# A change to a kernel

A Trainium2 kernel in raw Bass. Each change is traced through the code before it is run; then its result is given, and at the end why.

## The inputs

From the reference program:

~~~python
D_MODEL = 1024
BATCH = 1
SEQ = 256
DEPTH = 1
DEC_BATCH = 8
DEC_SEQ = 8
PAST_LEN = 2048
PAGE_SIZE = 128
H_A = 4
DK_A = 128
DV_A = 128
W_A = H_A * DV_A
CONV_W = 4
CONV_DIM = 2 * H_A * DK_A + W_A
GDN_CHUNK = 64
H_B = 4
DK_B = 64
DV_B = 128
W_B = H_B * DV_B
GK_RANK = 16
GLA_GATE_NORM = 16.0
GLA_CHUNK = 16
N_EXPERTS = 32
TOP_K = 4
D_FF = 1024
SWIGLU_LIMIT = 7.0
SWIGLU_ALPHA = 1.702
MOE_BLOCK = 128
RMS_EPS = 1e-6
IN_SIZES = (CONV_DIM, W_A, H_A, H_A, H_B * DK_B, H_B * DK_B, W_B, W_B, GK_RANK, D_MODEL, D_MODEL)
IN_DIM = sum(IN_SIZES)
kernel_name = "hybrid_gdn_gla_moe_step"
_drawn_inputs = setup_inputs
def setup_inputs(seed: int = 0) -> dict:
    key = jax.random.key(seed)
    ks = jax.random.split(key, 32)
    f32 = jnp.float32
    def nrm(k, shape, scale):
        return jax.random.normal(k, shape, f32) * scale
    L = DEPTH
    dt = jnp.exp(jax.random.uniform(ks[9], (L, H_A), f32, math.log(1e-3), math.log(1e-1)))
    return {
        "x_prompt": nrm(ks[0], (BATCH, SEQ, D_MODEL), 1.0),
        "x_sample": nrm(ks[1], (DEC_BATCH, DEC_SEQ, D_MODEL), 1.0),
        "state_gdn": nrm(ks[2], (L, DEC_BATCH, H_A, DK_A, DV_A), 0.5),
        "state_gdn_conv": nrm(ks[3], (L, DEC_BATCH, CONV_W - 1, CONV_DIM), 1.0),
        "state_gla": nrm(ks[4], (L, DEC_BATCH, H_B, DK_B, DV_B), 0.5),
        "norm1_w": 1.0 + nrm(ks[5], (L, D_MODEL), 0.02),
        "w_in": nrm(ks[6], (L, D_MODEL, IN_DIM), D_MODEL ** -0.5),
        "conv_w": nrm(ks[7], (L, CONV_W, CONV_DIM), CONV_W ** -0.5),
        "a_log": jnp.log(jax.random.uniform(ks[8], (L, H_A), f32, 1.0, 16.0)),
        "dt_bias": dt + jnp.log(-jnp.expm1(-dt)),
        "gdn_norm_w": 1.0 + nrm(ks[10], (L, DV_A), 0.02),
        "gla_gk_up": nrm(ks[11], (L, GK_RANK, H_B * DK_B), GK_RANK ** -0.5),
        "gla_gk_b": nrm(ks[12], (L, H_B * DK_B), 0.01),
        "gla_norm_w": 1.0 + nrm(ks[13], (L, DV_B), 0.02),
        "w_up_a": nrm(ks[14], (L, W_A, D_MODEL), W_A ** -0.5),
        "w_up_b": nrm(ks[15], (L, W_B, D_MODEL), W_B ** -0.5),
        "w_o": nrm(ks[16], (L, D_MODEL, D_MODEL), D_MODEL ** -0.5),
        "norm2_w": 1.0 + nrm(ks[17], (L, D_MODEL), 0.02),
        "w_router": nrm(ks[18], (L, D_MODEL, N_EXPERTS), D_MODEL ** -0.5),
        "b_router": nrm(ks[19], (L, N_EXPERTS), 0.01),
        "w_gate_up": nrm(ks[20], (L, N_EXPERTS, D_MODEL, 2 * D_FF), D_MODEL ** -0.5),
        "b_gate_up": nrm(ks[21], (L, N_EXPERTS, 2 * D_FF), 0.01),
        "w_down": nrm(ks[22], (L, N_EXPERTS, D_FF, D_MODEL), D_FF ** -0.5),
        "b_down": nrm(ks[23], (L, N_EXPERTS, D_MODEL), 0.01),
        "norm_f_w": 1.0 + nrm(ks[24], (D_MODEL,), 0.02),
    }
def setup_inputs(seed=0):
    import zlib
    import numpy as np
    out = dict(_drawn_inputs(seed))
    spreads = {}
    factors = {'gla_gk_b': 8.0, 'b_gate_up': 8.0, 'b_down': 8.0, 'norm_f_w': 2.849}
    for name, (base, spread) in spreads.items():
        noise = np.random.default_rng([zlib.crc32(name.encode()), seed]).standard_normal(out[name].shape)
        drawn = base * np.exp(spread * noise) if base else spread * noise
        out[name] = jnp.asarray(drawn.astype(out[name].dtype))
    for name, factor in factors.items():
        out[name] = (out[name] * factor).astype(out[name].dtype)
    return out
~~~

## The kernel

This version passes the check below. Parts that the changes do not touch are left out, as marked.

~~~python
from contextlib import ExitStack
import concourse.bass as bass
from concourse import mybir
F32 = mybir.dt.float32
U32 = mybir.dt.uint32
I32 = mybir.dt.int32
ALU = mybir.AluOpType
ACT = mybir.ActivationFunctionType
AX_X = mybir.AxisListType.X
D = 1024
KD = D // 128
HEADS = 4
# ... lines 13 to 16 left out
PROMPT, BATCHES, STEPS = 256, 8, 8
TOK = PROMPT + BATCHES * STEPS
TILE_N = [128, 128, 64]
TILE_0 = [0, 128, 256]
RANK = 16
# ... lines 22 to 29 left out
CATN = 3 + PROMPT + BATCHES * (3 + STEPS)
CATS = 3 + PROMPT
# ... lines 32 to 34 left out
RING = 12
MIX = 5
MIX_PANELS = 26
WO = 4
RING_USES = [-(-(MIX_PANELS - c) // MIX) if c < MIX else (1 if c < MIX + WO else 0) for c in range(RING)]
LEVELS = [1, 2, 4, 8, 16, 32, 64]
def levels_of(s):
    return LEVELS if s < 2 else LEVELS[:3]
def psum_order():
# ... lines 44 to 50 stand in the diff
        o += [f"L{lv}{s}{r}" for s in range(3 if lv == 0 else 2) for r in range(2)] + fill[lv]
    o += [f"gT{s}" for s in range(3)]
    for h in range(HEADS):
        o += [f"gB{h}", f"bB{h}", f"g{h}"]
        if h < 3:
            o += [f"ob{h}0", f"ob{h}1"] + ([f"gs{h}"] if h < 2 else [])
    o += [f"kT{s}" for s in range(3)] + [f"om{h}" for h in range(HEADS)]
    for s in range(3):
        o += [f"A{s}", f"Q{s}"]
# ... lines 60 to 67 left out
    o += ["rt0", "ga0", "v0", "gb0", "o0", "s0", "ga1", "ks1", "gb1", "rt1", "ga2", "v1", "gb2", "o1", "s1", "ks2",
          "rt2", "v2", "o2", "ga3"] + [f"on{h}" for h in range(HEADS)] + ["gb3"]
    for m in range(KD):
        if m < HEADS:
            o += [f"ss{m}0", f"ss{m}1", f"gss{m}0", f"gss{m}1"]
# ... lines 73 to 79 stand in the diff
def build(nc, x_prompt, x_sample, state_gdn, state_gdn_conv, state_gla, norm1_w, w_in, conv_w, a_log, dt_bias,
          gdn_norm_w, gla_gk_up, gla_gk_b, gla_norm_w, w_up_a, w_up_b, w_o, norm2_w, w_router, b_router,
          w_gate_up, b_gate_up, w_down, b_down, norm_f_w, y_prompt, y_sample, gdn_p, conv_p, gla_p, gdn_s,
          conv_s, gla_s):
    with ExitStack() as ctx:
        def sb(name, shape, dt=F32):
            return ctx.enter_context(nc.sbuf_tensor(name, shape, dt))
        def sem(name):
            return ctx.enter_context(nc.semaphore(name))
        def flat(t, a, shape):
            n = 1
            for k in shape:
                n *= k
            v = t[:, a:a + n]
            if len(shape) == 1:
                return v
            names = "abcd"[:len(shape)]
            return v.rearrange("p (" + " ".join(names) + ") -> p " + " ".join(names),
                               **dict(zip(names[1:], shape[1:])))
        ring = sb("ring", [128, RING * 2048])
        def slot(i):
            return ring[:, i * 2048:(i + 1) * 2048]
        ATg = flat(ring, MIX * 2048, (3, HEADS, 128))
        W0 = (MIX + 1) * 2048
        AT = flat(ring, W0, (3, HEADS, 128))
        attnT = flat(ring, W0 + 1536, (3, HEADS, 128))
        kbqg = flat(ring, W0 + 3072, (2, HEADS, TOK))
        W1 = W0 + 3072 + 2560
        cat = flat(ring, W1, (QT, CATN))
        T_ = flat(ring, W1, (3, HEADS, 128))
        TT = flat(ring, W1 + 1536, (3, HEADS, 128))
        X1 = flat(ring, W1 + 3072, (3, HEADS, 128))
        LT = flat(ring, W1 + 4608, (3, HEADS, 128))
        assert W1 + 6144 + 512 <= RING * 2048
        eq = flat(ring, W1 + 4608, (2, TOK))
        ek = flat(ring, W1 + 5248, (2, TOK))
        qt = flat(ring, W0 + 3072, (2, 2, TOK))
        kt = flat(ring, W0 + 4352, (2, 2, TOK))
# ... lines 118 to 120 left out
        x_tm = flat(xbuf, 0, (3, D))
# ... lines 122 to 125 left out
        hTb = sb("hTb", [128, KD * TOK])
        hT = flat(hTb, 0, (KD, TOK))
        h2b = sb("h2b", [128, QT * TOK])
        qkv = flat(h2b, 0, (QT, TOK))
        merged = flat(ring, (MIX + WO) * 2048, (KD, TOK))
        gate_b23 = flat(ring, W1 + 3072, (2, TOK))
        zgb = sb("zgb", [128, 8 * TOK])
        zg = flat(zgb, 0, (8, TOK))
        cst_rows = zgb[0:24, 0:QKV]
# ... lines 135 to 138 left out
        vTM = sb("vTM", [128, 3, 512])
        oAb = sb("oAb", [128, HEADS * TOK])
        oBb = sb("oBb", [128, HEADS * TOK])
        oA = flat(oAb, 0, (HEADS, TOK))
# ... lines 143 to 150 left out
        kdG.append(flat(ring, MIX * 2048 + 1536, (2, 128)))
# ... lines 152 to 154 left out
        tails = flat(ring, W0 + 768, (QT, 27))
        rows = sb("rows", [64, 128])
        cols = sb("cols", [128, 64])
        Lp = flat(ring, W0 + 1152, (2, 128))
# ... lines 159 to 164 stand in the diff
        absu = sb("absu", [128, 3, HEADS])
        soft = sb("soft", [128, 3, HEADS])
        beta = sb("beta", [128, 3, HEADS])
        g_tm = sb("g_tm", [128, 3, HEADS])
# ... lines 169 to 174 left out
        rs = sb("rs", [128, 8])
# ... lines 176 to 186 left out
        wr = sb("wr", [128, KD, EXPERTS])
        brt = sb("brt", [128, EXPERTS])
        ident = sb("ident", [128, 128])
        ones = sb("ones", [128, 128])
        triu = sb("triu", [128, 128])
        blk = flat(ring, W0 + 1536, (6, 128))
        lvm_hi = sb("lvm_hi", [128, 3, 128])
        lvm_lo = flat(ring, W1 + 6144, (4, 128))
# ... lines 195 to 200 left out
        eps = sb("eps", [128, 1])
        iota = sb("iota", [128, SLOTS])
        bank = [ctx.enter_context(nc.psum_tensor(f"bank{i}", [128, 512], F32)) for i in range(8)]
        xTe = flat(zgb, 0, (KD, 2 * SLOTS))
        pre = flat(zgb, 1024, (2, 512))
        y_sl = flat(hTb, 0, (D,))
# ... lines 207 to 209 left out
        hm = [flat(zgb, 2048, (4, 2, SLOTS)), flat(cv[:, :, :].rearrange("p a b -> p (a b)"), 0, (4, 2, SLOTS))]
# ... lines 211 to 214 left out
        vflat = vTM[:, :, :].rearrange("p a b -> p (a b)")
        slot_all = flat(vflat, 0, (3, NCOL))
        gate_all = flat(vflat, 3 * NCOL, (3, NCOL))
        h2 = flat(h2b, 0, (3, D))
# ... lines 219 to 230 stand in the diff
        rs_ready, xs_ready = sem("rs_ready"), sem("xs_ready")
# ... lines 232 to 237 stand in the diff
        lt_ready, t2t_ready, inv_ready = sem("lt_ready"), sem("t2t_ready"), sem("inv_ready")
        rt_ready, vm_ready, st_ready = sem("rt_ready"), sem("vm_ready"), sem("st_ready")
        osq_ready, onr_ready, gn_ready, o_ready = sem("osq_ready"), sem("onr_ready"), sem("gn_ready"), sem("o_ready")
        la_act, la_ready, lev_sub, lev_exp, lev_ready = (sem(n) for n in (
# ... lines 242 to 249 stand in the diff
        m_act, m_dve = sem("moe_act_chain"), sem("moe_dve_chain")
        xg_done, yt_done, t_full, gtr_done = sem("xg_done"), sem("yt_done"), sem("t_full"), sem("gtr_done")
        pre_done = sem("pre_done")
        acc_done, p_ready, gm_ready, hm_ready, sg_ready, pre_sig = (sem(n) for n in (
# ... lines 254 to 260 left out
        def full(eng, name):
            b, u = PSUM_USE[name]
            eng.wait_ge(pfull[b], u + 1)
            return bank[b]
        def freed(eng, name):
            b, u = PSUM_USE[name]
            eng.wait_ge(pfree[b], u + 1)
        def chain(eng, own):
            count = {}
            def step(ins, signal=None):
                s = signal or own
                count[s.name] = count.get(s.name, 0) + 1
                ins.then_inc(s, 1)
                eng.wait_ge(s, count[s.name])
            def free(ins, name):
                b, u = PSUM_USE[name]
                ins.then_inc(pfree[b], 1)
                eng.wait_ge(pfree[b], u + 1)
            return step, free
        def p3(bk, a, b):
            return bk[:, 0:a * b].rearrange("p (a b) -> p a b", b=b)
# ... lines 282 to 290 left out
        last_use = [f"qkv{2 * i + 1}" for i in range(6)] + ["qb1", "kb1", "z1", "z3", "vb2", "vb2", "g1", "g3"]
# ... lines 292 to 295 left out
        P_QB, P_KB, P_Z, P_VB, P_GB, P_M = 6, 7, 8, 10, 12, 14
        def expert_chunk(e, c):
            if c < 8:
                return w_gate_up[0][e, 128 * c:128 * c + 128, :] if isinstance(e, int) else \
                    w_gate_up[0][bass.ds(e, 1), 128 * c:128 * c + 128, :].rearrange("e p n -> p (e n)")
            r = 256 * (c - 8)
            if isinstance(e, int):
                return w_down[0][e, r:r + 256, :].rearrange("(k p) n -> p k n", p=128)
            return w_down[0][bass.ds(e, 1), r:r + 256, :].rearrange("e (k p) n -> p (e k) n", p=128)
        def chunk_dst(c):
            return slot(c) if c < 8 else slot(c).rearrange("p (k n) -> p k n", k=2)
# ... lines 307 to 314 stand in the diff
            sp.dma_start(rows[57:58, :], gla_norm_w).then_inc(s_rows, 16)
            sp.dma_start(rows[58:60, :], gla_gk_b[0].rearrange("(k p) -> k p", p=128)).then_inc(s_rows, 16)
            sp.dma_start(cst_rows, state_gdn_conv[0].rearrange("b w c -> (b w) c")).then_inc(s_rows, 16)
            for i in range(MIX):
                n = panels[i].shape[1]
                sp.dma_start(slot(i).rearrange("p (k n) -> p k n", k=n), panels[i]).then_inc(wfull[i], 16)
                if i == 0:
                    sp.dma_start(w_small[:, :, 0:8], win(C_AB, 8)).then_inc(s_small, 16)
                    sp.dma_start(w_small[:, :, 8:24], win(C_LR, 16)).then_inc(s_small, 16)
                    sp.dma_start(gk_up[:, :], gla_gk_up[0]).then_inc(s_small, 16)
                    sp.dma_start(hb[:, 0:4], dt_bias.to_broadcast([128, 4])).then_inc(s_misc, 16)
                    sp.dma_start(hb[:, 4:8], a_log.to_broadcast([128, 4])).then_inc(s_misc, 16)
            sp.dma_start(Sg[:, :, :], state_gdn[0].rearrange("b h d e -> d (b h) e")).then_inc(s_state, 16)
            sp.dma_start(Sl[:, :, :], state_gla[0].rearrange("b h d e -> (b h d) e")
                         .rearrange("(n p) e -> p n e", p=128)).then_inc(s_state, 16)
            sp.dma_start(wr[:, :, :], w_router[0].rearrange("(k p) e -> p k e", p=128)).then_inc(s_misc, 16)
            sp.dma_start(brt[:, :], b_router.to_broadcast([128, EXPERTS])).then_inc(s_misc, 16)
            for i in range(MIX, MIX_PANELS):
                full(sp, last_use[i - MIX])
                n = panels[i].shape[1]
                sp.dma_start(slot(i % MIX).rearrange("p (k n) -> p k n", k=n), panels[i]).then_inc(wfull[i % MIX], 16)
                if i == P_M + 8:
                    sp.wait_ge(o_ready, 2)
                    full(sp, f"gss{HEADS - 1}1")
                    for k in range(WO):
                        src = w_o[0][256 * k:256 * k + 256, :].rearrange("(k p) n -> p k n", p=128)
                        sp.dma_start(slot(MIX + k).rearrange("p (k n) -> p k n", k=2), src).then_inc(wfull[MIX + k], 16)
            for i in range(MIX_PANELS - MIX, MIX_PANELS):
# ... lines 343 to 349 stand in the diff
                for c in range(RING):
                    sp.wait_ge(wfree[c], e)
                    sp.dma_start(chunk_dst(c), expert_chunk(e_mod, c)).then_inc(wfull[c], 16)
            with sp.Fori(1, EXPERTS) as e:
                load_expert(e, e)
            sp.wait_ge(cnt_ready, 1)
# ... lines 356 to 359 left out
            for s in range(2):
                sp.wait_ge(fin_dve, s + 1)
                sp.dma_start(y_prompt[0, 128 * s:128 * s + 128, :], x_tm[:, s, :]).then_inc(y_out, 16)
            sp.wait_ge(fin_dve, 3)
            sp.dma_start(y_sample.rearrange("b t d -> (b t) d"), x_tm[0:64, 2, :]).then_inc(y_out, 16)
# ... lines 365 to 367 left out
        def _(pool):
# ... lines 369 to 372 left out
            step(pool.memset(eps[:, :], EPS), consts)
            step(pool.memset(ident[:, :], 0.0))
            select(ident[:, :], ident[:, :], [[-1, 128]], 0, 1, ALU.not_equal, 1.0)
# ... lines 376 to 384 left out
            for i in range(7):
                big = blk[:, i, :] if i < 6 else ones[:, :]
                small = blk[:, i - 1, :] if i > 0 else ident[:, :]
# ... lines 388 to 407 left out
            pool.dma_start(x_tm[:, 0:2, :], x_prompt[0].rearrange("(s p) d -> p s d", p=128)).then_inc(s_x2, 16)
            pool.dma_start(x_tm[0:64, 2, :], x_sample.rearrange("b t d -> (b t) d")).then_inc(s_x2, 16)
# ... lines 410 to 418 left out
            pool.dma_start(oAb[:, 0:D], norm2_w.to_broadcast([128, D])).then_inc(s_late, 16)
            pool.dma_start(oBb[:, 0:D], norm_f_w.rearrange("(a d) -> a d", a=1).to_broadcast([128, D])).then_inc(s_late, 16)
# ... lines 421 to 424 left out
        def _(pe):
            seen = []
            def take(name):
                assert psum_order()[len(seen)] == name, (name, psum_order()[len(seen)])
                seen.append(name)
                b, u = PSUM_USE[name]
                if u:
                    pe.wait_ge(pfree[b], u)
                return bank[b]
            def done(ins, name):
                ins.then_inc(pfull[PSUM_USE[name][0]], 1)
            def panel(i, k):
                return slot(i % MIX).rearrange("p (k n) -> p k n", k=k)
            def panel_in(i):
                pe.wait_ge(wfull[i % MIX], 16 * (i // MIX + 1))
            def fm(name, i, c0, rhs, kk=KD, m=128, k_of=None):
                o = take(name)
                w = panel(i, kk)
# ... lines 443 to 446 left out
            pe.wait_ge(s_rows, 16 * 6)
            o = take("cols")
            done(pe.transpose(o[:, 0:60], rows[0:60, :], ident[0:60, 0:60]), "cols")
            o = take("cst")
            for t in range(QT):
                mm = pe.transpose(o[:, 24 * t:24 * t + 24], cst_rows[:, 128 * t:128 * t + 128], ident[0:24, 0:24])
            done(mm, "cst")
            for s in range(3):
                n = TILE_N[s]
                pe.wait_ge(xs_ready, s + 1)
                for f in range(2):
                    o = take(f"xT{s}{f}")
                    for k in range(4):
                        mm = pe.transpose(o[:, 128 * k:128 * k + n], x_tm[0:n, s, 512 * f + 128 * k:512 * f + 128 * k + 128],
                                          ident[0:n, 0:n])
                    done(mm, f"xT{s}{f}")
            freed(pe, "xT21")
            for t in range(QT):
                panel_in(t // 2)
                done(fm(f"qkv{t}", t // 2, 128 * (t % 2), hT), f"qkv{t}")
            pe.wait_ge(s_small, 48)
            o = take("ab")
# ... lines 469 to 481 stand in the diff
                src = (oA if t < 4 else oB)[:, t % 4, :]
                done(pe.matmul(o[:, 0:TOK], ones[:, :], src, start=True, stop=True), f"nrm{t}")
# ... lines 484 to 501 stand in the diff
            freed(pe, "lr")
            for t in range(2):
                o = take(f"gk{t}")
                done(pe.matmul(o[:, 0:TOK], gk_up[:, 128 * t:128 * t + 128], lrT[:, :], start=True, stop=True), f"gk{t}")
# ... lines 506 to 508 left out
            for t in range(2):
                done(fm(f"kb{t}", P_KB, 128 * t, hT), f"kb{t}")
            for t in range(3):
                z(t)
            def gla_level(lv):
                pe.wait_ge(lev_ready, lv + 1)
                for s in range(3 if lv == 0 else 2):
                    n, a = TILE_N[s], TILE_0[s]
                    for r in range(2):
                        o = p3(take(f"L{lv}{s}{r}"), 2, 128)
# ... lines 519 to 525 left out
            o = take("gc")
            for s in range(3):
# ... lines 528 to 530 left out
                lhs = ones[0:n, 0:n] if s < 2 else b8[0:n, 0:n]
                mm = pe.matmul(o[0:n, 8 * s + 4:8 * s + 8], lhs, g_tm[0:n, s, :], start=True, stop=True)
# ... lines 533 to 535 left out
            vb(0)
            pe.wait_ge(tails_ready, 1)
            for g in range(3):
                o = take(f"tail{g}")
# ... lines 540 to 582 left out
            pe.wait_ge(s_state, 32)
# ... lines 584 to 746 left out
            pe.wait_ge(mrg_ready, KD)
            for i in range(WO):
                pe.wait_ge(wfull[MIX + i], 16)
            def wo(s, f):
                n, a = TILE_N[s], TILE_0[s]
                o = take(f"wo{s}{f}")
                for k in range(KD):
                    c = D * (k % 2) + 512 * f
                    mm = pe.matmul(o[0:n, :], merged[:, k, a:a + n], slot(MIX + k // 2)[:, c:c + 512],
                                   start=(k == 0), stop=(k == KD - 1))
                done(mm, f"wo{s}{f}")
            def turn_h2(s):
                n = TILE_N[s]
                pe.wait_ge(h2_ready, s + 1)
                for f in range(2):
                    o = p3(take(f"hT{s}{f}"), 4, 128)
                    for k in range(4):
                        mm = pe.transpose(o[:, k, 0:n], h2[0:n, s, 512 * f + 128 * k:512 * f + 128 * k + 128],
                                          ident[0:n, 0:n])
                    done(mm, f"hT{s}{f}")
            def logits(s):
                n, a = TILE_N[s], TILE_0[s]
                freed(pe, f"hT{s}1")
                freed(pe, f"hT{s}0")
                o = take(f"lg{s}")
                for k in range(KD):
                    mm = pe.matmul(o[0:n, 0:EXPERTS], hT[:, k, a:a + n], wr[:, k, :], start=(k == 0), stop=(k == KD - 1))
                done(mm, f"lg{s}")
            wo(0, 0)
            wo(0, 1)
            pe.wait_ge(s_late, 64)
            o = take("bgu")
            for g in range(4):
                mm = pe.transpose(o[:, 128 * g:128 * g + 128], Sg[:, 8 + g, :], ident[:, :])
            done(mm, "bgu")
            wo(1, 0)
            turn_h2(0)
# ... lines 784 to 792 stand in the diff
            pe.wait_ge(mask_ready, 3)
            for s in range(3):
                n = TILE_N[s]
                o = take(f"sl{s}")
# ... lines 797 to 799 left out
            o = take("cnt")
# ... lines 801 to 803 left out
            def gather(fs=(0, 1)):
                for f in fs:
                    o = p3(bank[7 - f], 4, 2 * SLOTS)
# ... lines 807 to 812 left out
            def turn_gates():
                for s in range(3):
                    n, a = TILE_N[s], TILE_0[s]
                    mm = pe.transpose(bank[7][:, a:a + n], Gsel[0:n, s, :], ident[0:n, 0:n])
                mm.then_inc(m_full[7], 1)
            def scatter(j0, acc0):
                for j in range(j0, j0 + 3):
                    s, f = j // 2, j % 2
                    n, a = TILE_N[s], TILE_0[s]
                    if j >= 2:
# ... lines 823 to 832 stand in the diff
                    for q in range(2):
                        mm = halves(bank[PRE[q]], xTe[:, c, SLOTS * x:SLOTS * x + SLOTS],
                                    slot(c)[:, FF * q:FF * q + FF], c == 0, c == KD - 1)
                    mm.then_inc(wfree[c], 1)
            def turn_pre():
                for q in range(2):
                    for j in range(4):
                        mm = pe.transpose(bank[FMB[q]][:, 128 * j:128 * j + 128], pre[:, q, 128 * j:128 * j + 128],
                                          ident[:, :])
                mm.then_inc(t_full, 1)
            def down(x, e):
                for c in range(KD, RING):
                    pe.wait_ge(wfull[c], e * 16 + 16 * (1 + RING_USES[c]))
                    for i in range(2):
                        k = 2 * (c - KD) + i
                        mm = halves(bank[DN[x]], hm[x][:, k % 4, k // 4, :], slot(c)[:, D * i:D * i + D], k == 0,
# ... lines 849 to 854 left out
            pe.wait_ge(gate_ready, 3)
            o = take("wT")
            for s in range(3):
                n, a = TILE_N[s], TILE_0[s]
                mm = pe.transpose(o[0:EXPERTS, a:a + n], gate_all[0:n, s, 0:EXPERTS], ident[0:n, 0:n])
# ... lines 860 to 863 left out
            pe.wait_ge(cnt_ready, 1)
# ... lines 865 to 898 left out
        def rms_act(step, src, n, acc, signal, scratch):
            step(nc.scalar.activation(scratch, src, ACT.Square, accum_out=ss[0:n, acc:acc + 1]))
            step(nc.scalar.activation(rs[0:n, acc:acc + 1], ss[0:n, acc:acc + 1], ACT.Sqrt, scale=1.0 / D,
                                      bias=eps[0:n, :]), signal)
        @block.scalar
        def _(act):
            step, free = chain(act, act_c)
            A = nc.scalar.activation
            def inv_roots(names, dst, width, signal):
                for i, name in enumerate(names):
                    o = full(act, name)
                    free(A(dst[:, i, :], o[:, 0:TOK], ACT.Ln, scale=1.0 / width, bias=eps[:, :]), name)
# ... lines 911 to 919 stand in the diff
                step(A(qkv[:, t, 0:PROMPT], cv[:, t % 2, 0:PROMPT], ACT.Silu))
                v = cv[:, t % 2, CATS:CATN].rearrange("p (b w) -> p b w", w=3 + STEPS)[:, :, 0:STEPS]
                step(A(qkv[:, t, PROMPT:TOK].rearrange("p (b w) -> p b w", w=STEPS), v, ACT.Silu), silu_done)
                if t < 8:
                    step(A((oA if t < 4 else oB)[:, t % 4, :], qkv[:, t, :], ACT.Square), sq_ready)
            for t in range(QT):
                o = full(act, f"qkv{t}")
                step(nc.scalar.copy(cat[:, t, 3:CATS], o[:, 0:PROMPT]))
                v = cat[:, t, CATS:CATN].rearrange("p (b w) -> p b w", w=3 + STEPS)[:, :, 3:]
                free(nc.scalar.copy(v, o[:, PROMPT:TOK].rearrange("p (b w) -> p b w", w=STEPS)), f"qkv{t}")
                if t >= 2:
# ... lines 931 to 939 stand in the diff
            freed(act, "cols")
            for t in range(2):
                o = full(act, f"gk{t}")
                free(A(G3[:, t, :], o[:, 0:TOK], ACT.Identity, bias=cols[:, 58 + t:59 + t]), f"gk{t}")
            step(A(ek[:, :, :], G3[:, :, :], ACT.Abs))
            step(A(ek[:, :, :], ek[:, :, :], ACT.Exp, scale=-1.0))
            step(A(ek[:, :, :], ek[:, :, :], ACT.Ln, bias=ones[:, 0:1]), la_act)
            act.wait_ge(ab_mid, 1)
            step(A(soft[:, :, :], absu[:, :, :], ACT.Exp, scale=-1.0))
            step(A(soft[:, :, :], soft[:, :, :], ACT.Ln, bias=ones[:, 0:1]))
            step(A(beta[:, :, :], ab[:, :, 4:8], ACT.Exp, scale=-1.0))
            act.wait_ge(s_misc, 64)
            step(A(hb[:, 4:8], hb[:, 4:8], ACT.Exp), ab_exp)
            inv_roots([f"nrm{t}" for t in range(4, 8)], oB, 1.0, nrm_ready)
            for t in range(2):
                o = full(act, f"kb{t}")
                free(nc.scalar.copy(kb3[:, t, :], o[:, 0:TOK]), f"kb{t}")
            def level_exp(lv):
                w = TOK if lv in (0, 4) else PROMPT
                act.wait_ge(lev_sub, lv + 1)
                step(A(eq[:, :, 0:w], (G3 if lv == 4 else eq)[:, :, 0:w], ACT.Exp))
                step(A(ek[:, :, 0:w], ek[:, :, 0:w], ACT.Exp), lev_exp)
            def silu_z(t):
                o = full(act, f"z{t}")
                free(A(zg[:, t, :], o[:, 0:TOK], ACT.Silu), f"z{t}")
# ... lines 965 to 971 stand in the diff
            level_exp(1)
            freed(act, "gc")
            step(A(kdf[:, :, :], kdf[:, :, :], ACT.Exp))
            step(A(glp[:, :, :], glp[:, :, :], ACT.Exp), kdf_ready)
# ... lines 976 to 978 left out
            for g in range(3):
                o = full(act, f"tail{g}")
                free(nc.scalar.copy(tail_tm[0:27, 512 * g:512 * g + 512], o[0:27, :]), f"tail{g}")
# ... lines 982 to 985 left out
            for s in range(3):
                n = TILE_N[s]
                o = full(act, f"gT{s}")
                free(nc.scalar.copy(kdG[s][0:n, :], o[0:n, 0:256]), f"gT{s}")
            oB_r = oB.rearrange("p (a r) t -> p r a t", r=2)
            for h in range(HEADS):
                o = full(act, f"gB{h}")
                for s in range(3):
                    n, a = TILE_N[s], TILE_0[s]
                    step(A(attnT[0:n, s, h, 0:n], o[0:n, a:a + n], ACT.Exp, bias=gneg[0:n, s, h:h + 1]))
                free(A(kbqg[:, 0, h, :], o[:, 0:TOK], ACT.Exp), f"gB{h}")
                o = full(act, f"g{h}")
                free(A(zg[:, 4 + h, :], o[:, 0:TOK], ACT.Silu), f"g{h}")
                if h == 0:
                    act.wait_ge(qk_ready, 8)
                if h < 3:
                    n, a = TILE_N[h], TILE_0[h]
                    for r in range(2):
                        o = p3(full(act, f"ob{h}{r}"), 2, 128)
                        free(nc.scalar.copy(oB_r[:, r, :, a:a + n], o[:, :, 0:n]), f"ob{h}{r}")
                if h == 0:
                    o = p3(full(act, "gs0"), 2, 256)
                    step(nc.scalar.copy(Slp[0:64, :, :], o[0:64, :, 0:128]))
# ... lines 1009 to 1012 left out
            def evac(name, dst, n, w=128):
                o = p3(full(act, name), HEADS, 128)
                free(nc.scalar.copy(dst, o[0:n, :, 0:w]), name)
# ... lines 1016 to 1023 left out
            def sigmoid_gate(nm, m):
                o = full(act, f"{nm}{m}")
                free(A((gate_a if nm == "ga" else gate_b)[m % 4], o[:, 0:TOK], ACT.Sigmoid), f"{nm}{m}")
            fills = [[("ga", 0), ("gb", 0)], [("ga", 2), ("gb", 2)], None]
            act.wait_ge(gn_ready, HEADS)
            for s in range(3):
                n, a = TILE_N[s], TILE_0[s]
# ... lines 1031 to 1036 left out
                if s < 2:
                    evac(f"o{s}", oA[:, :, a:a + n], 128, n)
# ... lines 1039 to 1042 left out
            freed(act, "o2")
            for h in range(HEADS):
                step(A(osq[:, h, :], oA[:, h, :], ACT.Square), osq_ready)
            sigmoid_gate("ga", 3)
            inv_roots([f"on{h}" for h in range(HEADS)], osq, DV, onr_ready)
            sigmoid_gate("gb", 3)
            for m in range(4, KD):
                act.wait_ge(mrg_ready, m - 3)
                sigmoid_gate("ga", m)
# ... lines 1052 to 1059 stand in the diff
                for f in range(2):
                    o = p3(full(act, f"hT{s}{f}"), 4, 128)
                    free(nc.scalar.copy(hT[:, 4 * f:4 * f + 4, a:a + n], o[:, :, 0:n]), f"hT{s}{f}")
            def route_weights(s):
                n = TILE_N[s]
                act.wait_ge(route_max, s + 1)
                step(A(rg4[0:n, s, :], rt8[0:n, s, 0:TOP], ACT.Exp, bias=rneg[0:n, s, 0:1],
                       accum_out=rneg[0:n, s, 1:2]), route_exp)
            norm2(0)
            o = full(act, "bgu")
            free(nc.scalar.copy(bcol[:, :], o[:, :]), "bgu")
# ... lines 1071 to 1076 stand in the diff
            take_h2(2)
            act.wait_ge(gtr_done, 1)
            step(nc.scalar.copy(y_sl[0:EXPERTS, :], bdn), yt_done)
            route_weights(2)
            def link(ins, s, value):
                ins.then_inc(s, 1)
                act.wait_ge(s, value)
            def take_tokens(f, value, done):
                b = 7 - f
                act.wait_ge(m_full[b], value)
                link(nc.scalar.copy(xTe[:, 4 * f:4 * f + 4, :], p3(bank[b], 4, 128)), xg_done, done)
            def take_pre(x, n):
                act.wait_ge(wfree[KD - 1], n * 2 + (x + 1))
                link(nc.scalar.copy(pre[:, 0, :], bank[PRE[0]][:, :]), m_act, n * 4 + (2 * x + 1))
                link(nc.scalar.copy(pre[:, 1, :], bank[PRE[1]][:, :]), pre_done, n * 2 + (x + 1))
            def sigmoid(x, n):
                act.wait_ge(pre_sig, n * 2 + (x + 1))
                link(A(sbuf_[:, :, :, :], gbuf[:, :, :, :], ACT.Sigmoid, scale=ALPHA), sg_ready, n * 2 + (x + 1))
            def take_y(x, n):
                act.wait_ge(wfree[RING - 1], n * 2 + (x + 1))
                for f in range(2):
                    ins = nc.scalar.copy(y_sl[SLOTS * x:SLOTS * x + SLOTS, 512 * f:512 * f + 512],
# ... lines 1099 to 1106 left out
            free(nc.scalar.copy(GTs[0:EXPERTS, :], o[0:EXPERTS, 0:TOK]), "wT")
            act.wait_ge(cnt_ready, 1)
# ... lines 1109 to 1120 left out
            for s in range(3):
                n = TILE_N[s]
                act.wait_ge(acc_done, its * 6 + (2 * s + 2))
                rms_act(step, x_tm[0:n, s, :], n, s, fin_act, zgb[0:n, 0:D])
        @block.vector
        def _(dve):
            step, free = chain(dve, dve_c)
            V = nc.vector
            TTo, TS, STT = V.tensor_tensor, V.tensor_scalar, V.scalar_tensor_tensor
            step(V.memset(kdf[:, :, :], 0.0))
            o = full(dve, "cols")
            free(V.tensor_copy(cols[:, 0:60], o[:, 0:60]), "cols")
            step(V.memset(cat[:, :, 0:3], 0.0))
            o = full(dve, "cst")
            v = cat[:, :, CATS:CATN].rearrange("p t (b w) -> p t b w", w=3 + STEPS)[:, :, :, 0:3]
            free(V.tensor_copy(v, o[:, 0:24 * QT].rearrange("p (t b w) -> p t b w", t=QT, w=3)), "cst")
            for s in range(3):
                n = TILE_N[s]
                dve.wait_ge(rs_ready, s + 1)
                step(V.reciprocal(rs[0:n, s:s + 1], rs[0:n, s:s + 1]))
                step(TS(x_tm[0:n, s, :], x_tm[0:n, s, :], rs[0:n, s:s + 1], None, ALU.mult), xs_ready)
            for s in range(3):
                n, a = TILE_N[s], TILE_0[s]
                for f in range(2):
                    o = p3(full(dve, f"xT{s}{f}"), 4, 128)
                    free(TTo(hT[:, 4 * f:4 * f + 4, a:a + n], o[:, :, 0:n], last(cols[:, 4 * f:4 * f + 4], n), ALU.mult),
                         f"xT{s}{f}")
            for t in range(QT):
                freed(dve, f"qkv{t}")
# ... lines 1150 to 1153 left out
                for j in range(1, 4):
                    step(STT(out=c, in0=cat[:, t, j:j + CONVN], scalar=cols[:, 8 + QT * j + t:9 + QT * j + t], in1=c,
                             op0=ALU.mult, op1=ALU.add), conv_done if j == 3 else None)
            step(V.tensor_copy(tails[:, :, 0:3], cat[:, :, PROMPT:PROMPT + 3]))
            v = cat[:, :, CATS:CATN].rearrange("p t (b w) -> p t b w", w=3 + STEPS)[:, :, :, STEPS:]
# ... lines 1159 to 1166 stand in the diff
                 ab_mid)
            def normalise(t):
                dve.wait_ge(nrm_ready, t + 1)
                r = (oA if t < 4 else oB)[:, t % 4, :]
                step(STT(out=qkv[:, t, :], in0=qkv[:, t, :], scalar=DK_A ** -0.5 if t < 4 else 1.0, in1=r, op0=ALU.mult,
# ... lines 1172 to 1174 left out
            step(V.memset(vTM[64:128, 2, :], 0.0))
            step(V.memset(ATg[64:128, 2, :, :], 0.0))
            dve.wait_ge(la_act, 1)
            step(STT(out=eq[:, :, :], in0=G3[:, :, :], scalar=0.0, in1=ek[:, :, :], op0=ALU.min, op1=ALU.subtract))
            for t in range(2):
                step(V.tensor_tensor_scan(G3[:, t, :], rst[:, :], eq[:, t, :], 0.0, ALU.mult, ALU.add))
# ... lines 1181 to 1190 left out
            def level_differences(lv):
                b = 8 << lv
                differences([(0, PROMPT, 16, 0), (PROMPT, TOK - PROMPT, 8, 0)] if lv == 0 else
                            [(0, PROMPT, 2 * b, b - 1)], True)
            def level_operands(lv):
                w = TOK if lv == 0 else PROMPT
# ... lines 1197 to 1362 left out
            def add_rows(name, s, f):
                n = TILE_N[s]
                o = full(dve, name)
                v = x_tm[0:n, s, 512 * f:512 * f + 512]
                free(TTo(v, v, o[0:n, :], ALU.add), name)
            def norm_rows(s):
                n = TILE_N[s]
                dve.wait_ge(x2_rs, s + 1)
                step(V.reciprocal(rs[0:n, 3 + s:4 + s], rs[0:n, 3 + s:4 + s]))
                step(STT(out=h2[0:n, s, :], in0=x_tm[0:n, s, :], scalar=rs[0:n, 3 + s:4 + s], in1=n2b[0:n, :],
                         op0=ALU.mult, op1=ALU.mult), h2_ready)
            def top4(s):
                n = TILE_N[s]
                o = full(dve, f"lg{s}")
                free(TTo(lgt[0:n, s, :], o[0:n, 0:EXPERTS], brt[0:n, :], ALU.add), f"lg{s}")
                step(V.max(rt8[0:n, s, :], lgt[0:n, s, :]))
                step(TS(rneg[0:n, s, 0:1], rt8[0:n, s, 0:1], -1.0, None, ALU.mult), route_max)
                step(V.max_index(ri8[0:n, s, :], rt8[0:n, s, :], lgt[0:n, s, :]))
                step(V.tensor_copy(rif[0:n, s, :], ri8[0:n, s, :]))
                for k in range(TOP):
                    step(STT(out=msk[0:n, s, :], in0=iota[0:n, 0:EXPERTS], scalar=rif[0:n, s, k:k + 1],
                             in1=msk[0:n, s, :], op0=ALU.is_equal, op1=ALU.add), mask_ready if k == TOP - 1 else None)
            def gates(s):
                n = TILE_N[s]
                dve.wait_ge(route_exp, s + 1)
                step(V.reciprocal(rneg[0:n, s, 1:2], rneg[0:n, s, 1:2]))
                step(TS(rg4[0:n, s, :], rg4[0:n, s, :], rneg[0:n, s, 1:2], None, ALU.mult))
                gate = gate_all[0:n, s, 0:EXPERTS]
                for k in range(TOP):
                    dst = gate if k == 0 else tmp32[0:n, :]
                    step(TS(dst, iota[0:n, 0:EXPERTS], rif[0:n, s, k:k + 1], rg4[0:n, s, k:k + 1], ALU.is_equal, ALU.mult))
                    if k:
                        step(TTo(gate, gate, tmp32[0:n, :], ALU.add), gate_ready if k == TOP - 1 else None)
            def gates_again(s):
                n = TILE_N[s]
                more = gate_all[0:n, s, EXPERTS:EXPERTS * ROUNDS].rearrange("p (r e) -> p r e", e=EXPERTS)
                step(V.tensor_copy(more, mid(gate_all[0:n, s, 0:EXPERTS], ROUNDS - 1)))
            step(V.memset(msk[:, :, :], 0.0))
            step(V.memset(gate_all[:, :, :], 0.0))
            step(V.memset(slot_all[:, :, :], -1.0))
            add_rows("wo00", 0, 0)
            add_rows("wo01", 0, 1)
            dve.wait_ge(s_late, 64)
            norm_rows(0)
            add_rows("wo10", 1, 0)
# ... lines 1408 to 1417 stand in the diff
            gates_again(1)
            top4(2)
            for s in range(3):
                n = TILE_N[s]
                o = full(dve, f"sl{s}")
                free(TTo(slot1[0:n, s, :], o[0:n, 0:EXPERTS], msk[0:n, s, :], ALU.mult), f"sl{s}")
                step(TS(slot_all[0:n, s, 0:EXPERTS], slot1[0:n, s, :], -1.0, None, ALU.add))
# ... lines 1425 to 1433 left out
            free(V.reduce_max(cmax[:, 0:1], o[:, 0:EXPERTS], AX_X), "cnt")
            step(TS(cmax[:, 1:1 + ROUNDS], iota[:, 0:ROUNDS], float(SLOTS), cmax[:, 0:1], ALU.mult, ALU.is_lt))
            step(V.reduce_sum(cmax[:, 6:7], cmax[:, 1:1 + ROUNDS], AX_X))
            step(TS(nit[:, 0:1], cmax[:, 6:7], float(PAIRS), None, ALU.mult))
            step(TS(nit[:, 1:2], cmax[:, 6:7], float(EXPERTS), None, ALU.mult), cnt_ready)
            gates(2)
            gates_again(2)
            for s in range(3):
                n = TILE_N[s]
                for r in range(1, ROUNDS):
                    step(TS(slot_all[0:n, s, EXPERTS * r:EXPERTS * r + EXPERTS], slot1[0:n, s, :], -1.0 - SLOTS * r, None,
                            ALU.add))
# ... lines 1446 to 1522 left out
~~~

## The check

Each version is built for the chip and then run in the instruction-level simulator with its race detector on. The run must end, and the outputs must be finite and agree with the reference within bounds. A version can fail by a data race, a semaphore race, a deadlock, NaN or inf, wrong values, a read of memory that it has not written, or a refusal by the build. The simulator fills memory that was never written with NaN and refuses most reads of bytes that still belong to an earlier tile.

## Change 1, to the kernel above

~~~diff
--- before.py
+++ after.py
@@ -44,7 +44,7 @@
     o = ["cols", "cst"]
     o += [f"xT{s}{f}" for s in range(3) for f in range(2)]
     o += [f"qkv{t}" for t in range(QT)]
-    o += ["ab", "lr"] + [f"nrm{t}" for t in range(4)] + ["qb0", "qb1", "gk0", "gk1"]
+    o += ["ab"] + [f"nrm{t}" for t in range(4)] + ["lr", "qb0", "qb1", "gk0", "gk1"]
     o += [f"nrm{t}" for t in range(4, 8)] + ["kb0", "kb1", "z0", "z1", "z2"]
     fill = [["gc", "z3"], ["vb0"] + [f"tail{g}" for g in range(3)], ["vb1"], ["vb2"]]
     for lv in range(4):
@@ -73,7 +73,7 @@
         else:
             o += [f"ga{m}", f"gb{m}"]
         o += [f"ua{m}", f"ub{m}"]
-    o += ["wo00", "wo01", "bgu", "wo10", "hT00", "hT01", "wo11", "lg0", "wo20", "hT10", "hT11", "wo21", "lg1"]
+    o += ["wo00", "wo01", "bgu", "wo10", "hT00", "hT01", "wo11", "lg0", "wo2", "hT10", "hT11", "lg1"]
     o += ["hT20", "hT21", "lg2"] + [f"sl{s}" for s in range(3)] + ["cnt", "wT"]
     return o
 PSUM_USE = {name: (i % 8, i // 8) for i, name in enumerate(psum_order())}
@@ -159,6 +159,7 @@
         w_small = flat(ring, W0, (KD, 24))
         gk_up = ring[0:RANK, W0 + 192:W0 + 448]
         lrT = ring[0:RANK, W0 + 448:W0 + 768]
+        lr_tm = flat(ring, W0 + 1092, (3, RANK))
         ab = sb("ab", [128, 3, 8])
         hb = sb("hb", [128, 8])
         u_dt = sb("u_dt", [128, 3, HEADS])
@@ -219,12 +220,14 @@
         bdn = Sg[0:EXPERTS, 0:8, :].rearrange("e a b -> e (a b)")
         n2b, nfb = oAb[:, 0:D], oBb[:, 0:D]
         PRE, FMB, DN = (0, 1), (2, 3), (4, 5)
+        wo_half = zgb[0:64, 1024:1536]
         wfull = [sem(f"wfull{i}") for i in range(RING)]
         wfree = [sem(f"wfree{i}") for i in range(RING)]
         pfull = [sem(f"pfull{i}") for i in range(8)]
         pfree = [sem(f"pfree{i}") for i in range(8)]
-        s_x, s_rows, s_small, s_misc, s_state = (sem(n) for n in (
-            "x_in", "rows_in", "small_in", "misc_in", "state_in"))
+        s_x = [sem(f"x_in{i}") for i in range(3)]
+        s_rows, s_small, s_misc, s_state = (sem(n) for n in (
+            "rows_in", "small_in", "misc_in", "state_in"))
         s_x2, s_late = sem("x_again"), sem("late_in")
         consts = sem("consts")
         act_c, dve_c, pool_c = sem("act_chain"), sem("dve_chain"), sem("pool_chain")
@@ -232,6 +235,7 @@
         conv_done, silu_done = sem("conv_done"), sem("silu_done")
         tails_ready = sem("tails_ready")
         sq_ready, nrm_ready, qk_ready = sem("sq_ready"), sem("nrm_ready"), sem("qk_ready")
+        lr_ready = sem("lr_ready")
         ab_exp, ab_mid, g_ready = sem("ab_exp"), sem("ab_mid"), sem("g_ready")
         gneg_ready, dt_exp, kdf_ready, kb_ready = sem("gneg_ready"), sem("dt_exp"), sem("kdf_ready"), sem("kb_ready")
         dt_ready = sem("dt_ready")
@@ -242,8 +246,8 @@
             "la_act", "la_ready", "lev_sub", "lev_exp", "lev_ready"))
         at_ready, kd_ready, qg_ready = sem("at_ready"), sem("kd_ready"), sem("qg_ready")
         sig_ready, mrg_ready = sem("sig_ready"), sem("mrg_ready")
-        x2_ready, x2_rs, h2_ready, route_max, route_exp, mask_ready, gate_ready, slot_ready, cnt_ready = (sem(n) for n in (
-            "x2_ready", "x2_rs", "h2_ready", "route_max", "route_exp", "mask_ready", "gate_ready", "slot_ready", "cnt_ready"))
+        x2_ready, x2_rs, h2_ready, half_ready, route_max, route_exp, mask_ready, gate_ready, slot_ready, cnt_ready = (sem(n) for n in (
+            "x2_ready", "x2_rs", "h2_ready", "half_ready", "route_max", "route_exp", "mask_ready", "gate_ready", "slot_ready", "cnt_ready"))
         out_sem, y_out = sem("outputs"), sem("y_out")
         fin_act, fin_dve = sem("fin_act"), sem("fin_dve")
         m_full = [sem(f"mfull{i}") for i in range(8)]
@@ -307,8 +311,9 @@
         block = ctx.enter_context(nc.Block())
         @block.sync
         def _(sp):
-            sp.dma_start(x_tm[:, 0:2, :], x_prompt[0].rearrange("(s p) d -> p s d", p=128)).then_inc(s_x, 16)
-            sp.dma_start(x_tm[0:64, 2, :], x_sample.rearrange("b t d -> (b t) d")).then_inc(s_x, 16)
+            for s in range(2):
+                sp.dma_start(x_tm[:, s, :], x_prompt[0, 128 * s:128 * s + 128, :]).then_inc(s_x[s], 16)
+            sp.dma_start(x_tm[0:64, 2, :], x_sample.rearrange("b t d -> (b t) d")).then_inc(s_x[2], 16)
             sp.dma_start(rows[0:8, :], norm1_w[0].rearrange("(k p) -> k p", p=128)).then_inc(s_rows, 16)
             sp.dma_start(rows[8:56, :], conv_w[0].rearrange("j (t p) -> (j t) p", p=128)).then_inc(s_rows, 16)
             sp.dma_start(rows[56:57, :], gdn_norm_w).then_inc(s_rows, 16)
@@ -343,7 +348,7 @@
                 full(sp, last_use[i])
                 c = i % MIX
                 sp.dma_start(chunk_dst(c), expert_chunk(0, c)).then_inc(wfull[c], 16)
-            full(sp, "wo21")
+            full(sp, "wo2")
             for c in range(MIX, RING):
                 sp.dma_start(chunk_dst(c), expert_chunk(0, c)).then_inc(wfull[c], 16)
             def load_expert(e, e_mod):
@@ -469,13 +474,9 @@
             for s in range(3):
                 n = TILE_N[s]
                 for k in range(KD):
-                    mm = pe.matmul(o[0:n, 8 * s:8 * s + 8], hT[:, k, TILE_0[s]:TILE_0[s] + n], w_small[:, k, 0:8],
+                    mm = pe.matmul(o[0:n, 24 * s:24 * s + 24], hT[:, k, TILE_0[s]:TILE_0[s] + n], w_small[:, k, :],
                                    start=(k == 0), stop=(k == KD - 1))
             done(mm, "ab")
-            o = take("lr")
-            for k in range(KD):
-                mm = pe.matmul(o[0:RANK, 0:TOK], w_small[:, k, 8:24], hT[:, k, :], start=(k == 0), stop=(k == KD - 1))
-            done(mm, "lr")
             def norm_qk(t):
                 pe.wait_ge(sq_ready, t + 1)
                 o = take(f"nrm{t}")
@@ -484,18 +485,32 @@
             def z(t):
                 panel_in(P_Z + t // 2)
                 done(fm(f"z{t}", P_Z + t // 2, 128 * (t % 2), hT), f"z{t}")
+            def halves(o, lhs, w, start, stop, width=512):
+                for f in range(2):
+                    mm = pe.matmul(o[64 * f:64 * f + 64, 0:width], lhs, w[f] if isinstance(w, list) else
+                                   w[:, width * f:width * f + width], start=start, stop=stop)
+                return mm
             def vb(s):
                 n = TILE_N[s]
                 panel_in(P_VB)
                 panel_in(P_VB + 1)
                 o = take(f"vb{s}")
-                for f in range(2):
+                for k in range(KD if s == 2 else 0):
+                    mm = halves(o, hT[:, k, PROMPT:TOK], [panel(P_VB + f, KD)[:, k, :] for f in range(2)], k == 0,
+                                k == KD - 1, 256)
+                for f in range(2 if s < 2 else 0):
                     for k in range(KD):
                         mm = pe.matmul(o[0:n, 256 * f:256 * f + 256], hT[:, k, TILE_0[s]:TILE_0[s] + n],
                                        panel(P_VB + f, KD)[:, k, :], start=(k == 0), stop=(k == KD - 1))
                 done(mm, f"vb{s}")
             for t in range(4):
                 norm_qk(t)
+            pe.wait_ge(lr_ready, 1)
+            o = take("lr")
+            for s in range(3):
+                n = TILE_N[s]
+                mm = pe.transpose(o[0:RANK, TILE_0[s]:TILE_0[s] + n], lr_tm[0:n, s, :], ident[0:n, 0:n])
+            done(mm, "lr")
             panel_in(P_QB)
             for t in range(2):
                 done(fm(f"qb{t}", P_QB, 128 * t, hT), f"qb{t}")
@@ -784,9 +799,12 @@
             wo(1, 1)
             pe.wait_ge(s_misc, 64)
             logits(0)
-            wo(2, 0)
+            o = take("wo2")
+            for k in range(KD):
+                mm = halves(o, merged[:, k, PROMPT:TOK], slot(MIX + k // 2)[:, D * (k % 2):D * (k % 2) + D], k == 0,
+                            k == KD - 1)
+            done(mm, "wo2")
             turn_h2(1)
-            wo(2, 1)
             logits(1)
             turn_h2(2)
             logits(2)
@@ -823,10 +841,6 @@
                         pe.wait_ge(acc_done, acc0 + j - 1)
                     pe.matmul(bank[7 - j % 2][0:n, :], GTs[:, a:a + n], y_sl[:, 512 * f:512 * f + 512], start=True,
                               stop=True).then_inc(m_full[7 - j % 2], 1)
-            def halves(o, lhs, w, start, stop):
-                for f in range(2):
-                    mm = pe.matmul(o[64 * f:64 * f + 64, :], lhs, w[:, 512 * f:512 * f + 512], start=start, stop=stop)
-                return mm
             def gate_up(x, e):
                 for c in range(KD):
                     pe.wait_ge(wfull[c], e * 16 + 16 * (1 + RING_USES[c]))
@@ -911,9 +925,10 @@
                 for i in range(len(names)):
                     step(A(dst[:, i, :], dst[:, i, :], ACT.Exp, scale=-0.5), signal)
             act.wait_ge(consts, 1)
-            act.wait_ge(s_x, 32)
-            for s in range(3):
-                n = TILE_N[s]
+            step(A(rs[:, 7:8], eps[:, :], ACT.Sqrt))
+            for s in range(3):
+                n = TILE_N[s]
+                act.wait_ge(s_x[s], 16)
                 rms_act(step, x_tm[0:n, s, :], n, s, rs_ready, h2b[0:n, 0:D])
             def silu_conv(t):
                 act.wait_ge(conv_done, t + 1)
@@ -931,9 +946,12 @@
                     silu_conv(t - 2)
             silu_conv(QT - 2)
             silu_conv(QT - 1)
+            o = p3(full(act, "ab"), 3, 24)
+            step(nc.scalar.copy(lr_tm[:, 0:2, :], o[:, 0:2, 8:24]))
+            step(nc.scalar.copy(lr_tm[0:64, 2, :], o[0:64, 2, 8:24]), lr_ready)
+            inv_roots([f"nrm{t}" for t in range(4)], oA, 1.0, nrm_ready)
             o = full(act, "lr")
             free(nc.scalar.copy(lrT[:, :], o[0:RANK, 0:TOK]), "lr")
-            inv_roots([f"nrm{t}" for t in range(4)], oA, 1.0, nrm_ready)
             for t in range(2):
                 o = full(act, f"qb{t}")
                 free(nc.scalar.mul(qb3[:, t, :], o[:, 0:TOK], DK_B ** -0.5), f"qb{t}")
@@ -965,7 +983,11 @@
             def take_vb(s):
                 n = TILE_N[s]
                 o = full(act, f"vb{s}")
-                free(nc.scalar.copy(vTM[0:n, s, :], o[0:n, :]), f"vb{s}")
+                if s < 2:
+                    free(nc.scalar.copy(vTM[0:n, s, :], o[0:n, :]), f"vb{s}")
+                else:
+                    step(nc.scalar.copy(vTM[0:64, s, 0:256], o[0:64, 0:256]))
+                    free(nc.scalar.copy(vTM[0:64, s, 256:512], o[64:128, 0:256]), f"vb{s}")
             level_exp(0)
             for t in range(3):
                 silu_z(t)
@@ -1052,8 +1074,11 @@
                 sigmoid_gate("gb", m)
             def norm2(s):
                 n = TILE_N[s]
-                freed(act, f"wo{s}0")
-                freed(act, f"wo{s}1")
+                if s < 2:
+                    freed(act, f"wo{s}0")
+                    freed(act, f"wo{s}1")
+                else:
+                    freed(act, "wo2")
                 rms_act(step, x_tm[0:n, s, :], n, 3 + s, x2_rs, zgb[0:n, 0:D])
             def take_h2(s):
                 n, a = TILE_N[s], TILE_0[s]
@@ -1071,6 +1096,8 @@
             take_h2(0)
             norm2(1)
             route_weights(0)
+            o = full(act, "wo2")
+            step(nc.scalar.copy(wo_half, o[64:128, :]), half_ready)
             take_h2(1)
             norm2(2)
             route_weights(1)
@@ -1159,8 +1186,9 @@
             step(V.tensor_copy(tails[:, :, 3:27].rearrange("p t (b w) -> p t b w", w=3), v), tails_ready)
             dve.wait_ge(consts, 3)
             o = full(dve, "ab")
-            step(V.tensor_copy(ab[:, 0:2, :], p3(o, 3, 8)[:, 0:2, :]))
-            free(V.tensor_copy(ab[0:64, 2, :], o[0:64, 16:24]), "ab")
+            step(V.tensor_copy(ab[:, 0:2, :], p3(o, 3, 24)[:, 0:2, 0:8]))
+            dve.wait_ge(lr_ready, 1)
+            free(V.tensor_copy(ab[0:64, 2, :], o[0:64, 48:56]), "ab")
             dve.wait_ge(s_misc, 64)
             step(TTo(u_dt[:, :, :], ab[:, :, 0:4], mid(hb[:, 0:4], 3), ALU.add))
             step(STT(out=absu[:, :, :], in0=u_dt[:, :, :], scalar=-1.0, in1=u_dt[:, :, :], op0=ALU.mult, op1=ALU.max),
@@ -1408,10 +1436,12 @@
             add_rows("wo11", 1, 1)
             norm_rows(1)
             top4(0)
-            add_rows("wo20", 2, 0)
             gates(0)
             gates_again(0)
-            add_rows("wo21", 2, 1)
+            dve.wait_ge(half_ready, 1)
+            step(TTo(x_tm[0:64, 2, 512:D], x_tm[0:64, 2, 512:D], wo_half, ALU.add))
+            o = full(dve, "wo2")
+            free(TTo(x_tm[0:64, 2, 0:512], x_tm[0:64, 2, 0:512], o[0:64, :], ALU.add), "wo2")
             norm_rows(2)
             top4(1)
             gates(1)
~~~

### Trace

1. The hunks, in order.
- psum_order: "lr" moves behind nrm0..3. "wo20" and "wo21" become one "wo2", so later names shift down one index.
- New `lr_tm` at ring W0+1092, shape (3,16). New `wo_half = zgb[0:64, 1024:1536]`.
- `s_x` becomes three semaphores; `lr_ready` and `half_ready` are added.
- SP: three x loads; `full(sp, "wo2")`.
- PE: "ab" is 24 columns per tile; `halves` moves up and gains `width`; vb2 uses halves; "lr" is built by transposes; "wo2" uses halves.
- ACT: a warm-up Sqrt into `rs[:, 7:8]`; per-tile x waits; copies from "ab" into `lr_tm`; the "lr" copy moves after inv_roots; take_vb(2) splits; norm2(2) waits on "wo2"; copy into `wo_half`.
- DVE: new "ab" column offsets with a `lr_ready` wait; the two wo2 adds.

2. x loads. Each DMA has its own semaphore, +16, and `act.wait_ge(s_x[s], 16)` precedes rms_act for s = 0, 1, 2. DVE touches `x_tm` after `rs_ready` s+1, which follows that wait. The warm-up reads `eps` after `act.wait_ge(consts, 1)`. The printed code uses rs columns 0..5, so column 7 collides with nothing printed, and `step` waits on it.

3. Does `lr_tm` overlap anything? Offsets from W0: w_small 0..192, gk_up 192..448, lrT 448..768, tails 768..768+QT·27. QT is 12 (`cols` index 8+QT·j+t spans rows 8..56 for four taps), so tails ends at 768+324 = 1092. `lr_tm` takes 1092..1140 and Lp starts at 1152, so it fills a gap. `AT` (0..1536) aliases it, but the A{s} names come far later in psum_order than "lr", and the PE transposes out of `lr_tm` precede them.

4. Bank numbers early on: cols 0, cst 1, xT 2..7, qkv0..11 at 8..19, ab 20 (bank 4, use 2). New order: nrm0..3 at 21..24 (banks 5, 6, 7, 0), lr 25 (bank 1, use 3), qb0 26 as before. take("lr") waits pfree[1] ≥ 3, the free of qkv9 (index 17), done by ACT earlier. nrm0..3 wait on qkv5, qkv10, qkv11 and qkv8 in some pairing (indices 13→5 was use 1, 21 is use 2: qkv5; 22: qkv6; 23: qkv7; 24: qkv8), all freed in ACT's qkv loop. The PE take order ab, nrm0..3, lr, qb0 matches the assert.

5. Deadlock around `lr_ready`? PE: ab, norm_qk 0..3 (needs `sq_ready` from silu_conv), then `pe.wait_ge(lr_ready, 1)`. ACT: all silu_conv, `full(act, "ab")`, two copies, `lr_ready`, inv_roots on nrm0..3, `full(act, "lr")`. silu_conv needs `conv_done` from DVE's conv loop, which precedes DVE's "ab" block. No cycle forms.

6. "ab" accumulation. Three groups share bank 4 at columns 0..24, 24..48, 48..72, each finished before the next start. The Trainium skill, PSUM — Partial Sum Buffer, states that a first matmul clears written-bits and not data, so finished groups survive. Columns 8..24 of `w_small` hold the C_LR weights, giving token-major lr; the transposes land at o[0:16, 0:128], [128:256], [256:320], covering `o[0:RANK, 0:TOK]`. DVE reads 48:56 for tile 2, the first 8 of its 24. Values are right.

7. Bank 4 now has two readers. ACT: `o = p3(full(act, "ab"), 3, 24)`, then `copy(lr_tm[:, 0:2, :], o[:, 0:2, 8:24])` on partitions 0..127, then the tile-2 copy signalling `lr_ready`. DVE: `full(dve, "ab")`, then `step(V.tensor_copy(ab[:, 0:2, :], p3(o, 3, 24)[:, 0:2, 0:8]))`, and only then `dve.wait_ge(lr_ready, 1)`. Is DVE's first copy ordered against ACT's two copies? Both wait only on pfull[4] ≥ 3.
- DVE before ACT: ACT's preceding waits are `conv_done` up to 12, signalled on DVE's last conv op, which is before the tails copies and before this ab copy. Nothing later from DVE reaches ACT before its copies.
- ACT before DVE: DVE's waits before the copy are `freed(dve, "qkv11")`, whatever lines 1150 to 1153 hold (left out), `consts` and pfull. Those lines sit inside the conv loop, before `conv_done` 12, while ACT's copies come after `conv_done` 12, so they cannot order ACT's copies first.
The two reads are unordered, on one bank and the same four quadrants, at disjoint columns. The Trainium skill, PSUM — Partial Sum Buffer, states that a ScalarE read with a VectorE read on one bank and quadrant collides, disjoint columns included, and that colliding readers get wrong data. This is a PSUM bank conflict. In time the two are close: DVE runs two small tails copies after the last conv op, ACT runs a few Silu ops.
The second DVE copy and the free do follow `lr_ready`, so the next PE use of bank 4 is safe.

8. vb2. halves writes o[0:64, 0:256] and o[64:128, 0:256], interleaved over k = 0..7, each with start at k = 0. These are quadrants 0-1 and 2-3, independent zero regions. ACT moves partitions 64..127 to `vTM[0:64, 2, 256:512]`, the same columns that f = 1 filled before. Both copies are on ACT, the free on the second. `last_use` names "vb2" for both panels and the PE order of vb is unchanged.

9. wo2. For k, `slot(MIX + k // 2)[:, D*(k%2):...]` is 1024 wide; half f takes 512f..512f+512, matching the old `c`. Readers: ACT copies o[64:128] and signals `half_ready`; DVE waits on it, adds `wo_half`, then reads o[0:64] and frees. The two PSUM readers are ordered here.
- `wo_half` against `zgb[0:n, 0:D]`, the rms scratch: columns 0..1024 against 1024..1536, disjoint. `pre` aliases 1024..2048 but is written in take_pre, after `cnt_ready`, which DVE raises later than its add. Earlier zg contents feed the merge, done before `mrg_ready` KD, which gates wo2.
- norm2(2): `freed(act, "wo2")` follows both adds since the first is `step`-waited.
- Cycle? ACT: route_weights(0), full wo2. PE reaches wo2 after logits(0), needing take_h2(0). DVE: top4(0), gates(0) needs `route_exp` 1, raised before the copy. take("wo2") waits on the name eight back, the m = 7 "ub7", freed before `mrg_ready`. hT10, hT11, lg1, hT20 reuse wo00, wo01, bgu, wo10, all freed earlier. lg2 reuses hT01, sl0 wo11, sl1 lg0, sl2 wo2, cnt hT10, wT hT11. No cycle.
- SP: wo2 is the last reader of slots 5..8. The load now starts earlier relative to turn_h2(1); `merged` in slots 9.. is last read by wo2 itself, and matmuls finish in program order.

10. The shift by one changes which bank "cnt" and "wT" occupy against the fixed MoE banks; the MoE entry lines 865 to 898 are left out, so this is not decided by the printed code. PE waits on `cnt_ready` before the loop.

11. Weighing. The build has no evident objection: operands start at partitions 0 or 64, shapes fit one bank. No deadlock or value error was found. The one fault is step 7: DVE's first "ab" copy stands above its `lr_ready` wait, leaving it unordered with ACT's reads of bank 4. It is present on every schedule as a missing ordering and is met early, well before wo2 and the MoE. The forecast is a data race reported as a PSUM bank conflict; a pass would need the detector to ignore read-against-read on a bank.

Verdict before the run: it fails with a data race (chance of passing: 24 in 100).

### Result

The version failed with a data race.

~~~text
PsumBankConflict: PSUM bank conflict (core 0): Activation READ(bank4) and the earlier DVE READ(bank4) both use PSUM bank 4, partitions 0-31, and nothing orders them: the earlier instruction is DVE instruction #67 and engine Activation is only synchronized with DVE instructions through #64.
Prior Instruction I-3130 : DVE TensorCopy wait:S[pfull4]>=3 out=[dt.float32@ab_set:[[24, 128], [1, 16]]] in=[dt.float32@bank4_set:[[512, 128], [24, 2], [1, 8]]]  update:S[dve_chain]++1
Current Instruction I-2381 : ACT TensorCopy wait:S[pfull4]>=3 out=[dt.float32@ring_set+13380:[[24576, 128], [1, 32]]] in=[dt.float32@bank4_set+8:[[512, 128], [24, 2], [1, 16]]]  update:S[act_chain]++1
~~~

## Trying a fix

Step 7 found this fault: DVE instruction #67, the copy out of `p3(o, 3, 24)[:, 0:2, 0:8]`, stands above the `lr_ready` wait, and Activation, synchronized with DVE only through #64, reads bank 4 unordered with it. Raising `dve.wait_ge(lr_ready, 1)` above that copy orders both DVE reads after both ACT reads.

~~~diff
--- before.py
+++ after.py
@@ -1187,6 +1187,6 @@
             dve.wait_ge(consts, 3)
             o = full(dve, "ab")
+            dve.wait_ge(lr_ready, 1)
             step(V.tensor_copy(ab[:, 0:2, :], p3(o, 3, 24)[:, 0:2, 0:8]))
-            dve.wait_ge(lr_ready, 1)
             free(V.tensor_copy(ab[0:64, 2, :], o[0:64, 48:56]), "ab")
             dve.wait_ge(s_misc, 64)
~~~

`lr_ready` is raised by ACT's second copy, and the first is waited on by `step`, so no read of bank 4 by DVE can meet one by ACT. ACT reaches that copy after `conv_done` 12, which DVE raised earlier, so no cycle forms. What remains is a fault hidden behind this one: the left-out MoE entry with banks shifted by one name, the `lr_tm` gap beside `tails`, or `wo_half`. These outweigh any risk in the moved line. Chance of passing: 71 in 100.

The patched version passed the check.

The pass confirms that with `dve.wait_ge(lr_ready, 1)` above both DVE copies nothing conflicts in the simulator; the patched version was not run on a chip. It cures the fault and keeps the whole change. It gives up the overlap of DVE's first "ab" copy with ACT's two copies. The opposite order should also serve, but it was not run: ACT would wait for both of DVE's "ab" reads before it fills `lr_tm`. DVE's `lr_ready` wait would have to go, since the two waits would otherwise form a cycle. No hunk was tested alone.

## Why change 1 failed

The deciding rule comes from the Trainium skill, PSUM — Partial Sum Buffer: two engines on one bank and quadrant must be ordered, reads against reads and disjoint columns included. Before the change DVE was the only printed reader of "ab", so no such order was needed. A chip would be harmed whenever the reads overlap in time: `PSUM_COLLISION`, status 1004 and wrong data in the reads (not run on a chip here).

The trace in hindsight. The forecast before the run was right, and step 7 decided it.

Step 4: "qkv5, qkv10, qkv11 and qkv8" is false; nrm0..3 wait on qkv5..qkv8, as its parenthesis says.

Step 9: "eight back, the m = 7 "ub7"" is false; it is wo00, and the list is off by one: hT10, hT11, lg1, hT20 reuse wo01, bgu, wo10, hT00; lg2 reuses wo11, sl0 lg0, sl1 wo2, sl2 hT10, cnt hT11, wT lg1.

Steps 2, 3 and 10 leaned on left-out lines. The patched version's pass settles the "cnt"/"wT" bank doubt in the simulator; the failing version's message shows that the detector checks read against read.

To carry over. When a change adds a second engine reading a PSUM bank, check that the ordering wait stands above the first read of the later engine, not only above the read that frees the bank; disjoint columns in the same quadrants give no protection.
